# A change to a kernel

A Trainium2 kernel in Tile for eight cores. Each change is traced through the code before it is run; then its result is given, and at the end why.

## The reference

~~~python
import math
import jax, jax.numpy as jnp
from jax import lax
import numpy as np
D_MODEL = 2048
BATCH = 1
SEQ = 256
DEPTH = 1
GRID_W = 64
CTX_LEN = 256
CONV_WIDTH = D_MODEL // 2
CONV_TAPS = 3
N_DIFF_HEADS = 8
DIFF_HEAD_DIM = 64
ATTN_WIDTH = N_DIFF_HEADS * 2 * DIFF_HEAD_DIM
ROPE_THETA = 10000.0
AXIS_ROT = DIFF_HEAD_DIM // 2
Q_BLOCK = 128
RMS_EPS = 1e-6
QK_SCALE = DIFF_HEAD_DIM ** -0.5
A_OFF = 0
Q_OFF = A_OFF + 4 * CONV_WIDTH
K_OFF = Q_OFF + ATTN_WIDTH
V_OFF = K_OFF + ATTN_WIDTH
ZB_OFF = V_OFF + ATTN_WIDTH
G_OFF = ZB_OFF + ATTN_WIDTH
PROJ_COLS = G_OFF + 2 * D_MODEL
kernel_name = "hybrid_shortconv_diffattn_dit_block"
def _rms(x):
    xf = x.astype(jnp.float32)
    return (xf * lax.rsqrt(jnp.mean(xf * xf, axis=-1, keepdims=True) + RMS_EPS)).astype(x.dtype)
def _axial_rope_tables(n_tokens, dtype):
    rows = n_tokens // GRID_W
    row = jnp.repeat(jnp.arange(rows, dtype=jnp.float32), GRID_W)
    col = jnp.tile(jnp.arange(GRID_W, dtype=jnp.float32), rows)
    inv_freq = ROPE_THETA ** (-jnp.arange(0, AXIS_ROT, 2, dtype=jnp.float32) / AXIS_ROT)
    ang_r = row[:, None] * inv_freq
    ang_c = col[:, None] * inv_freq
    ang = jnp.concatenate([ang_r, ang_r, ang_c, ang_c], axis=-1)
    return jnp.cos(ang).astype(dtype), jnp.sin(ang).astype(dtype)
def _rotate_half(y):
    y1, y2 = jnp.split(y, 2, axis=-1)
    return jnp.concatenate([-y2, y1], axis=-1)
def _apply_axial_rope(t, cos, sin):
    tr, tc = jnp.split(t, 2, axis=-1)
    rot = jnp.concatenate([_rotate_half(tr), _rotate_half(tc)], axis=-1)
    return t * cos[:, None, None, :] + rot * sin[:, None, None, :]
def _heads_qk(t):
    return t.reshape(t.shape[0], t.shape[1], N_DIFF_HEADS, 2, DIFF_HEAD_DIM)
def _heads_v(t):
    return t.reshape(t.shape[0], t.shape[1], N_DIFF_HEADS, 2 * DIFF_HEAD_DIM)
def _diff_softmax_mix(q, k, v, lam):
    s = jnp.einsum("bqhcd,bkhcd->bchqk", q, k).astype(jnp.float32)
    p = jax.nn.softmax(s, axis=-1)
    a = p[:, 0] - lam * p[:, 1]
    return jnp.einsum("bhqk,bkhe->bqhe", a.astype(v.dtype), v)
def _latent_diff_attention(q, k_lat, v_lat, k_ctx, v_ctx, lam):
    b, s = q.shape[0], q.shape[1]
    k = jnp.concatenate([k_lat, k_ctx], axis=1)
    v = jnp.concatenate([v_lat, v_ctx], axis=1)
    n_blk = s // Q_BLOCK
    q_blocks = q.reshape(b, n_blk, Q_BLOCK, N_DIFF_HEADS, 2, DIFF_HEAD_DIM).transpose(1, 0, 2, 3, 4, 5)
    out = lax.map(lambda qb: _diff_softmax_mix(qb, k, v, lam), q_blocks)
    return out.transpose(1, 0, 2, 3, 4).reshape(b, s, N_DIFF_HEADS, 2 * DIFF_HEAD_DIM)
def _short_conv_branch(p_a, conv_w, w_out_a):
    xa, gb, gc, za = jnp.split(p_a, 4, axis=-1)
    u = gc * xa
    up = jnp.pad(u, ((0, 0), (1, 1), (0, 0)))
    y = conv_w[0] * up[:, :-2] + conv_w[1] * up[:, 1:-1] + conv_w[2] * up[:, 2:]
    return (gb * y * jax.nn.silu(za)) @ w_out_a
def _diff_attn_out(o, zb, subln_w, lam_init, w_out_b):
    o = _rms(o) * subln_w * (1.0 - lam_init)
    o = o.reshape(o.shape[0], o.shape[1], ATTN_WIDTH)
    return (o * jax.nn.silu(zb)) @ w_out_b
def _merge(y_a, y_b, p_g, w_o):
    g_a, g_b = jnp.split(jax.nn.sigmoid(p_g), 2, axis=-1)
    return (g_a * y_a + g_b * y_b) @ w_o
def setup_float32(seed: int = 0) -> dict:
    key = jax.random.key(0)
    ks = jax.random.split(key, 14)
    f32 = jnp.float32
    x = jax.random.normal(ks[0], (BATCH, SEQ, D_MODEL), f32)
    c = jax.random.normal(ks[1], (BATCH, D_MODEL), f32)
    ctx = jax.random.normal(ks[2], (BATCH, CTX_LEN, D_MODEL), f32)
    c_ctx = jax.random.normal(ks[3], (D_MODEL,), f32)
    w_ada = jax.random.normal(ks[4], (DEPTH, D_MODEL, 3 * D_MODEL), f32) * (0.5 * D_MODEL ** -0.5)
    b_ada = jax.random.normal(ks[5], (DEPTH, 3 * D_MODEL), f32) * 0.01
    w_in = jax.random.normal(ks[6], (DEPTH, D_MODEL, PROJ_COLS), f32) * (D_MODEL ** -0.5)
    conv_w = jax.random.normal(ks[7], (DEPTH, CONV_TAPS, CONV_WIDTH), f32) * (CONV_TAPS ** -0.5)
    diff_lambda = jax.random.normal(ks[8], (DEPTH, 4, DIFF_HEAD_DIM), f32) * 0.1
    subln_w = 1.0 + 0.01 * jax.random.normal(ks[9], (DEPTH, 2 * DIFF_HEAD_DIM), f32)
    w_out_a = jax.random.normal(ks[10], (DEPTH, CONV_WIDTH, D_MODEL), f32) * (CONV_WIDTH ** -0.5)
    w_out_b = jax.random.normal(ks[11], (DEPTH, ATTN_WIDTH, D_MODEL), f32) * (ATTN_WIDTH ** -0.5)
    w_o = jax.random.normal(ks[12], (DEPTH, D_MODEL, D_MODEL), f32) * (D_MODEL ** -0.5)
    final_norm_w = 1.0 + 0.01 * jax.random.normal(ks[13], (D_MODEL,), f32)
    return {"x": x, "c": c, "ctx": ctx, "c_ctx": c_ctx, "w_ada": w_ada, "b_ada": b_ada,
            "w_in": w_in, "conv_w": conv_w, "diff_lambda": diff_lambda, "subln_w": subln_w,
            "w_out_a": w_out_a, "w_out_b": w_out_b, "w_o": w_o, "final_norm_w": final_norm_w}
def reference_float32(x, c, ctx, c_ctx, w_ada, b_ada, w_in, conv_w, diff_lambda, subln_w,
              w_out_a, w_out_b, w_o, final_norm_w):
    cos, sin = _axial_rope_tables(x.shape[1], x.dtype)
    for l in range(DEPTH):
        lam_init = 0.8 - 0.6 * math.exp(-0.3 * l)
        dl = diff_lambda[l].astype(jnp.float32)
        lam = jnp.exp(jnp.sum(dl[0] * dl[1])) - jnp.exp(jnp.sum(dl[2] * dl[3])) + lam_init
        shift, scale, gate = jnp.split(jax.nn.silu(c) @ w_ada[l] + b_ada[l], 3, axis=-1)
        c_shift, c_scale, c_gate = jnp.split(jax.nn.silu(c_ctx) @ w_ada[l] + b_ada[l], 3, axis=-1)
        h = _rms(x) * (1.0 + scale[:, None]) + shift[:, None]
        hc = _rms(ctx) * (1.0 + c_scale) + c_shift
        if l + 1 < DEPTH:
            pc = hc @ w_in[l]
            q_c = _heads_qk(pc[..., Q_OFF:K_OFF]) * QK_SCALE
            k_c = _heads_qk(pc[..., K_OFF:V_OFF])
            v_c = _heads_v(pc[..., V_OFF:ZB_OFF])
            o_c = _diff_softmax_mix(q_c, k_c, v_c, lam)
            y_ac = _short_conv_branch(pc[..., A_OFF:Q_OFF], conv_w[l], w_out_a[l])
            y_bc = _diff_attn_out(o_c, pc[..., ZB_OFF:G_OFF], subln_w[l], lam_init, w_out_b[l])
            ctx_next = ctx + c_gate * _merge(y_ac, y_bc, pc[..., G_OFF:], w_o[l])
        else:
            pkv = hc @ w_in[l][:, K_OFF:ZB_OFF]
            k_c = _heads_qk(pkv[..., :ATTN_WIDTH])
            v_c = _heads_v(pkv[..., ATTN_WIDTH:])
            ctx_next = ctx
        p = h @ w_in[l]
        q = _apply_axial_rope(_heads_qk(p[..., Q_OFF:K_OFF]), cos, sin) * QK_SCALE
        k = _apply_axial_rope(_heads_qk(p[..., K_OFF:V_OFF]), cos, sin)
        v = _heads_v(p[..., V_OFF:ZB_OFF])
        o = _latent_diff_attention(q, k, v, k_c, v_c, lam)
        y_a = _short_conv_branch(p[..., A_OFF:Q_OFF], conv_w[l], w_out_a[l])
        y_b = _diff_attn_out(o, p[..., ZB_OFF:G_OFF], subln_w[l], lam_init, w_out_b[l])
        x = x + gate[:, None] * _merge(y_a, y_b, p[..., G_OFF:], w_o[l])
        ctx = ctx_next
    return _rms(x) * final_norm_w
_drawn_inputs = setup_float32
def setup_float32(seed=0):
    import zlib
    import numpy as np
    out = dict(_drawn_inputs(seed))
    spreads = {}
    factors = {'b_ada': 7.352, 'diff_lambda': 8.0, 'subln_w': 8.0, 'final_norm_w': 5.563}
    for name, (base, spread) in spreads.items():
        noise = np.random.default_rng([zlib.crc32(name.encode()), seed]).standard_normal(out[name].shape)
        drawn = base * np.exp(spread * noise) if base else spread * noise
        out[name] = __import__('jax').numpy.asarray(drawn.astype(out[name].dtype))
    for name, factor in factors.items():
        out[name] = (out[name] * factor).astype(out[name].dtype)
    return out
def setup_inputs():
    return {k: jnp.asarray(v).astype(jnp.bfloat16) for k, v in setup_float32(0).items()}
def reference(**inputs):
    out = reference_float32(**{k: v.astype(jnp.float32) for k, v in inputs.items()})
    return jax.tree.map(lambda v: v.astype(jnp.bfloat16), out)
~~~

## The kernel

This version passes the check below.

~~~python
import math
import numpy as np
import concourse.bass as bass
from concourse import mybir
from concourse.kernels.custom_comms.operand import DstId, remote_transfer
from concourse.libnrt import PhysicalAddress, get_dma_mask_from_physical, logical_to_physical_core_id
P = 128
D = 2048
KT = 16
T = 256
CW = 1024
Q_OFF = 4096
K_OFF = 5120
V_OFF = 6144
ZB_OFF = 7168
G_OFF = 8192
EPS = 1e-6
LAM_INIT = 0.8 - 0.6 * math.exp(0.0)
QK = 64 ** -0.5
LAG = 4
WARM = (10, 4, 10)
COLS = ("core_a", "core_b", "hbm")
def input_shard_spec():
    return {
        "x": (None, None, COLS),
        "ctx": (None, None, COLS),
        "conv_w": (None, None, COLS),
        "w_out_a": (None, None, COLS),
        "w_out_b": (None, None, COLS),
        "w_o": (None, None, COLS),
        "final_norm_w": (COLS,),
    }
def _tables():
    rows = T // 64
    inv = (10000.0 ** (-np.arange(0, 32, 2, dtype=np.float32) / 32)).astype(np.float32)
    inv = np.concatenate([inv, inv])[:, None]
    ar, ac = inv * np.arange(rows, dtype=np.float32), inv * np.arange(64, dtype=np.float32)
    parts = []
    for f in (np.cos, np.sin):
        by_row = np.concatenate([f(ar), np.ones_like(ar)], 0)
        by_col = np.concatenate([np.ones_like(ac), f(ac)], 0)
        parts += [np.tile(by_row, (2, 1)), np.tile(by_col, (2, 1))]
    rot = np.zeros((P, P), np.float32)
    for m in range(P):
        base, j = m // 32 * 32, m % 32
        if j < 16:
            rot[base + j + 16, m] = -1.0
        else:
            rot[base + j - 16, m] = 1.0
    return np.concatenate([*parts, rot], 1).astype(mybir.dt.np(mybir.dt.bfloat16))
def _peers(arm):
    node = arm.node_id_4 & 1
    base = arm.logical - arm.logical % 8
    return [logical_to_physical_core_id(base + r, node) for r in range(8)], arm.logical % 8
def _engines(src, dst, n, taken=0):
    free = get_dma_mask_from_physical(src, dst) & ~taken
    mine = [e for e in range(15, -1, -1) if free >> e & 1][:n]
    assert len(mine) == n
    return sum(1 << e for e in mine)
def kernel(tc, ins, outs):
    nc = tc.nc
    bf, f32, i32 = mybir.dt.bfloat16, mybir.dt.float32, mybir.dt.int32
    A = mybir.AluOpType
    F = mybir.ActivationFunctionType
    E = mybir.EngineType
    X = mybir.AxisListType.X
    out = outs[0]
    w_in, w_ada, w_o = ins["w_in"][0], ins["w_ada"][0], ins["w_o"][0]
    w_oa, w_ob = ins["w_out_a"][0], ins["w_out_b"][0]
    V, S, G, SY, TE = nc.vector, nc.scalar, nc.gpsimd, nc.sync, nc.tensor
    table = nc.inline_tensor(_tables(), name="rope_tab")
    with (
        tc.sbuf_pool(name="sb", bufs=1) as sb,
        tc.psum_pool(name="pmm", bufs=3) as pmm,
        tc.psum_pool(name="pst", bufs=3) as pst,
        tc.psum_pool(name="ptr", bufs=2) as ptr,
    ):
        def tl(name, shape, dt=bf, tag=None):
            return sb.tile(shape, dt, name=name, tag=tag or name)
        def mm_tile():
            return pmm.tile([P, 512], f32, name="mm")
        def st_tile():
            return pst.tile([P, 512], f32, name="st")
        def tr_tile():
            return ptr.tile([P, 1024], bf, name="tr")
        def after(i, *deps):
            for d in deps:
                tc.add_manual_dep(i.ins, d.ins.name, mybir.DependencyInfo(mybir.DependencyClass.Sync, mybir.DependencyReason.DATA),
                                  reason="order of exchanges")
        def rsqrt16(m, name, mid=None):
            a = tl(name + "_a", [P, 1], f32)
            y = tl(name + "_y", [P, 1], f32)
            V.tensor_scalar(y[:].bitcast(i32), m.bitcast(i32), -0.5, float(0x5F3759DF), A.mult, A.add)
            V.scalar_tensor_tensor(a[:], y[:], m, y[:], A.mult, A.mult)
            V.tensor_scalar(y[:], a[:], -3.0, y[:], A.add, A.mult)
            if mid:
                mid()
            V.scalar_tensor_tensor(a[:], y[:], m, y[:], A.mult, A.mult)
            V.tensor_scalar(y[:], a[:], -12.0, y[:], A.add, A.mult)
            return y
        bulk = []
        def load(dst, src):
            i = SY.dma_start(out=dst, in_=src)
            if len(bulk) >= LAG:
                after(i, bulk[-LAG])
            bulk.append(i)
            return i
        xc = tl("xc", [P, 2, 2, 256])
        cin = tl("cin", [P, 2, KT])
        NR = T // 64
        tab = tl("tab", [P, 2 * (NR + 64) + P])
        cs = [tl(n, [P, T]) for n in ("cosT", "sinT")]
        idt = tl("idt", [P, 256])
        ident, onesq = idt[:, 0:128], idt[:, 128:256]
        cosT, sinT, rot = cs[0][:], cs[1][:], tab[:, 2 * (NR + 64):]
        ones = onesq[0:1, :]
        first = SY.dma_start(out=xc[:, 0], in_=ins["x"][0].rearrange("(t p) c -> p t c", p=P))
        S.dma_start(out=xc[:, 1], in_=ins["ctx"][0].rearrange("(t p) c -> p t c", p=P))
        z_e = [tl(f"z_e{i}", [P, 8, 256]) for i in range(2)]
        S.dma_start(out=cin[:, 0], in_=ins["c"][0].rearrange("(p k) -> p k", p=P))
        G.dma_start(out=cin[:, 1], in_=ins["c_ctx"][:].rearrange("(p k) -> p k", p=P))
        b_r = tl("b_r", [1, 768])[:, :]
        cw = tl("cw", [P, 4])
        cst = tl("cst", [P, 8], f32)
        dl = tl("dl", [P, 256])
        fw = tl("fw", [P, 256])
        wada = tl("wada", [P, 3, KT, 256])
        wav = w_ada.rearrange("(p k) c -> p k c", p=P)
        def load_ada(s):
            off = (2048, 0, 4096)[s]
            for q in range(4):
                src = wav[:, 4 * q:4 * q + 4, bass.ds(pid * 256 + off, 256)]
                r = load(wada[:, s, 4 * q:4 * q + 4], src)
                if s == 1 and q == 0:
                    SY.dma_start(out=b_r.rearrange("o (s c) -> o s c", s=3),
                             in_=ins["b_ada"][:].rearrange("o (s c) -> o s c", s=3)[:, :, bass.ds(pid * 256, 256)])
        hold = []
        for arm in tc.SwitchCoreId([E.SP], n=256):
            at = 2048 + arm.logical % 8 * 256
            for q in range(4):
                bulk.append(SY.dma_start(out=wada[:, 0, 4 * q:4 * q + 4], in_=wav[:, 4 * q:4 * q + 4, at:at + 256]))
                tc.add_manual_dep(bulk[-1].ins, first.ins.name,
                                  mybir.DependencyInfo(mybir.DependencyClass.NoSync, mybir.DependencyReason.DATA), reason="order on SP")
        del bulk[:-4]
        pid = SY.partition_id()
        load_ada(1)
        wiv = w_in.rearrange("(k p) c -> p k c", p=P)
        par, pair = pid & 1, pid >> 1
        sec_off = [(Q_OFF, ZB_OFF), (K_OFF, V_OFF), (0, 1024), (2048, 3072)]
        wsec = []
        for i, (e, o) in enumerate(sec_off):
            w = tl(f"w_s{i}", [P, KT, 256])
            for q in range(4):
                if i < 2:
                    ks = slice(q % 2 * 8 + q // 2, q % 2 * 8 + 8, 2)
                    if (i, q) in ((0, 3), (1, 0)):
                        a = ks.start
                        hold.append(load(w[:, a:a + 4:2], wiv[:, a:a + 4:2, bass.ds(pair * 256 + par * (o - e) + e, 256)]))
                        bulk.pop()
                        ks = slice(a + 4, ks.stop, 2)
                else:
                    ks = slice(4 * q, 4 * q + 4)
                r = load(w[:, ks], wiv[:, ks, bass.ds(pair * 256 + par * (o - e) + e, 256)])
            wsec.append(w)
            if i == 1:
                after(SY.dma_start(out=tab[:], in_=table[:, :]), bulk[-1])
        wg = tl("wg", [P, 2, KT, 256])
        for s in range(2):
            for q in range(4):
                load(wg[:, s, 4 * q:4 * q + 4], wiv[:, 4 * q:4 * q + 4, bass.ds(pid * 256 + G_OFF + s * D, 256)])
            if s == 0:
                load_ada(2)
        wo = tl("wo", [P, KT, 256])
        for q in range(4):
            load(wo[:, 4 * q:4 * q + 4], w_o.rearrange("(k p) c -> p k c", p=P)[:, 4 * q:4 * q + 4])
        wout = tl("wout", [P, 2, 8, 256])
        for s, w in ((0, w_oa), (1, w_ob)):
            for q in range(2):
                r = load(wout[:, s, 4 * q:4 * q + 4], w.rearrange("(k p) c -> p k c", p=P)[:, 4 * q:4 * q + 4])
        hold.append(r)
        xres = xc[:, 0]
        ss_m = tl("ss_m", [P, 4], f32)
        ss_e = tl("ss_e", [P, 8, 4], f32)
        h_m = [[tl(f"h_m{w}{i}", [P, 256]) for i in range(2)] for w in range(2)]
        h_e = [[tl(f"h_e{w}{i}", [P, 8, 256]) for i in range(2)] for w in range(2)]
        e0 = tl("e0", [P, 2, 512])
        e1 = tl("e1", [P, 2, 256])
        e2 = tl("e2", [P, 2, 512])
        d0 = tl("d0", [P, 2, 512])
        d1 = tl("d1", [P, 2, 256])
        d2 = tl("d2", [P, 2, 512])
        ua_m = tl("ua_m", [P, T])
        ua_e = tl("ua_e", [P, 8, T])
        ub_m = [tl(f"ub_m{i}", [P, P]) for i in range(2)]
        ub_e = [tl(f"ub_e{i}", [P, 8, P]) for i in range(2)]
        m_m = [[tl(f"m_m{i}{j}", [P, P]) for j in range(2)] for i in range(2)]
        m_e = [[tl(f"m_e{i}{j}", [P, 8, P]) for j in range(2)] for i in range(2)]
        z_m = [tl(f"z_m{i}", [P, 256]) for i in range(2)]
        s_m = [tl(f"s_m{i}", [P, 2], f32) for i in range(2)]
        s_e = [tl(f"s_e{i}", [P, 8, 2], f32) for i in range(2)]
        shared = [ss_e, *h_e[0], *h_e[1], d0, d1, d2, ua_e, *ub_e, *m_e[0], *m_e[1], *z_e, *s_e]
        wz = tl("wz", [P, 384])
        tiny = tl("tiny", [P, 17], f32)
        V.memset(tiny[:], EPS / 16)
        eps16 = tiny[:, 1:17]
        V.memset(wz[:], 0.0)
        V.memset(onesq, 1.0)
        S.activation(tiny[:, 0:1], tiny[:, 0:1], F.Tanh)
        with (
            tc.collective(replica_groups=[list(range(8))], shared_outs=[t[:] for t in shared], sems=25) as cc,
            tc.manual_schedule(engines={E.PE, E.DVE, E.Activation, E.Pool}),
        ):
            sems = iter(cc.sems)
            def gather(dst, src):
                s = next(sems)
                inc = cc.remote_dma_broadcast_einops(dst, src, remote_sem=s, repeat="R p f -> S p R f")
                cc.wait_inc(s, inc, acquire=[dst])
            def pair_swap(dst, src, rest=None):
                s = next(sems)
                for arm in tc.SwitchCoreId([E.Pool], n=256):
                    phys, me = _peers(arm)
                    own, to = me % 2, phys[me ^ 1]
                    mask = _engines(arm.pa.phys, to, 16)
                    cc.remote_dma(dst[:, own], src[:, 1 - own], remote_sem=s, pid=PhysicalAddress.from_phys(to).pnc,
                                  routing_id=arm.pa.rid, dma_engine_mask=mask)
                    G.tensor_copy(dst[:, own], src[:, own])
                    if rest:
                        rest(me)
                cc.wait_inc(s, 16, acquire=[dst[:]])
            def to_rank0(*pairs, done=None):
                ss = [next(sems) for _ in pairs]
                for arm in tc.SwitchCoreId([E.Pool], n=256):
                    phys, me = _peers(arm)
                    mask = _engines(arm.pa.phys, phys[0], 8)
                    for s, (dst, src) in zip(ss, pairs):
                        cc.remote_dma(dst[:, me], src, remote_sem=s, pid=PhysicalAddress.from_phys(phys[0]).pnc,
                                      routing_id=arm.pa.rid, dma_engine_mask=mask, local_sem=done)
                    if me == 0:
                        for s, (dst, src) in zip(ss, pairs):
                            cc.wait_inc(s, 64, acquire=[dst])
            def warm(n):
                p = mm_tile() if n else None
                for i in range(n):
                    TE.matmul(p[:, 0:256], wz[:, 0:128], wz[:, 128:384], start=True, stop=True)
            G.affine_select(out=ident, in_=onesq, compare_op=A.is_equal, fill=0.0, base=0, pattern=[[-1, P]], channel_multiplier=1)
            for w in range(2):
                for t in range(2):
                    sq = tl(f"sq{w}{t}", [P, 256])
                    o = ss_m[:, 2 * w + t:2 * w + t + 1]
                    if w and t:
                        S.activation(sq[:], xc[:, w, t], F.Square, accum_out=o)
                    else:
                        V.scalar_tensor_tensor(sq[:], xc[:, w, t], 1.0, xc[:, w, t], A.mult, A.mult, accum_out=o)
            gather(ss_e[:], ss_m[:])
            th = tl("th_c", [P, 2, KT], f32)
            S.activation(th[:], cin[:], F.Tanh, scale=0.5)
            sc_f = tl("sc_f", [P, 2, KT], f32)
            V.scalar_tensor_tensor(sc_f[:], th[:], 1.0, cin[:], A.add, A.mult)
            sc = tl("sc", [P, KT, 2])
            V.tensor_scalar(sc[:].rearrange("p k c -> p c k"), sc_f[:], 0.5, None, A.mult)
            pa = [mm_tile(), st_tile()]
            mod_m = tl("mod_m", [P, 8], f32)
            def ada_out(s):
                return pa[s][:, 0:32].rearrange("p (t x) -> p t x", t=2)[:, :, 0:2]
            def ada_bias(s):
                for t in range(2):
                    TE.matmul(pa[s][:, 16 * t:16 * t + 16], b_r[:, (1 - s) * 256 + t * 128:(1 - s) * 256 + t * 128 + 128], ones[:, 0:16], start=False, stop=False)
            def ada_cols(s, ks):
                if ks[0] == 0:
                    TE.matmul(pa[s][:, 0:32], wz[:, 0:128], wz[:, 128:160], start=True, stop=False)
                for k in ks:
                    for t in range(2):
                        TE.matmul(pa[s][:, 16 * t:16 * t + 16], wada[:, s, k, t * 128:t * 128 + 128], sc[:, k, :].unsqueeze(1).broadcast_to([P, 8, 2]), start=False, stop=False)
                    if k == 7 and s == 1:
                        ada_bias(s)
                if ks[-1] == KT - 1 and s == 1:
                    TE.matmul(pa[s][:, 0:32], wz[:, 0:128], wz[:, 128:160], start=False, stop=True)
            warm(WARM[0])
            ada_cols(0, range(KT))
            warm(WARM[1])
            ms = tl("ms", [P, 4], f32)
            V.tensor_reduce(ms[:], ss_e[:].rearrange("p r c -> p c r"), X, A.add)
            V.tensor_scalar(ms[:], ms[:], 1.0 / D, EPS, A.mult, A.add)
            ry = tl("ry", [P, 4], f32)
            ra = tl("ra", [P, 4], f32)
            V.tensor_scalar(ry[:].bitcast(i32), ms[:].bitcast(i32), -0.5, float(0x5F3759DF), A.mult, A.add)
            for c in (-3.0, -12.0):
                V.tensor_tensor(ra[:], ry[:], ry[:], A.mult)
                V.tensor_tensor(ra[:], ra[:], ms[:], A.mult)
                V.scalar_tensor_tensor(ry[:], ra[:], c, ry[:], A.add, A.mult)
            xn = tl("xn", [P, 2, 2, 256])
            for w in range(2):
                for t in range(2):
                    V.tensor_scalar(xn[:, w, t], xc[:, w, t], ry[:, 2 * w + t:2 * w + t + 1], 1.0 / 16, A.mult, A.mult)
            ada_cols(1, range(4))
            ada_bias(0)
            TE.matmul(pa[0][:, 0:32], wz[:, 0:128], wz[:, 128:160], start=False, stop=True)
            V.tensor_scalar(mod_m[:, 0:4].rearrange("p (t w) -> p t w", t=2), ada_out(0), 1.0, None, A.add)
            ada_cols(1, range(4, 8))
            xT = []
            def transposed(w):
                pt = tr_tile()
                for i in range(2):
                    for t in range(2):
                        TE.transpose(pt[:, (i * 2 + t) * 128:(i * 2 + t + 1) * 128], xn[:, w, t, i * 128:(i + 1) * 128], ident)
                xT.append(pt)
            transposed(0)
            hs0 = tl("hs0", [P, 256], f32)
            V.tensor_scalar(hs0[:], xT[0][:, 0:256], mod_m[:, 0:1], None, A.mult)
            ada_cols(1, range(8, 12))
            transposed(1)
            ada_cols(1, range(12, KT))
            def modulate(w, i, eng):
                o, src = h_m[w][i][:], xT[w][:, i * 256:(i + 1) * 256]
                a, b = mod_m[:, i * 2 + w:i * 2 + w + 1], mod_m[:, 4 + i * 2 + w:4 + i * 2 + w + 1]
                if eng is S:
                    return S.activation(o, src, F.Identity, scale=a, bias=b)
                return V.tensor_scalar(o, src, a, b, A.mult, A.add)
            for i in range(2):
                hf = slice(i * 128, (i + 1) * 128)
                V.tensor_tensor(h_m[0][0][:, hf], hs0[:, hf], pa[1][:, 0:1].broadcast_to([P, 128]), A.add)
                gather(h_e[0][0][:, :, hf], h_m[0][0][:, hf])
            V.tensor_copy(mod_m[:, 4:8].rearrange("p (t w) -> p t w", t=2), ada_out(1))
            after(hold[0], modulate(0, 1, S))
            gather(h_e[0][1][:], h_m[0][1][:])
            for i in range(2):
                after(modulate(1, i, V), hold[1])
                gather(h_e[1][i][:], h_m[1][i][:])
            warm(WARM[2])
            def hk(w, k):
                return h_e[w][k % 2][:, k // 2]
            KO = [*range(0, KT, 2), *range(1, KT, 2)]
            def project(ws, t, w, o, mid=None):
                for k in KO:
                    if mid and k == KO[8]:
                        mid()
                    TE.matmul(o, ws[:, k, t * 128:(t + 1) * 128], hk(w, k), start=(k == KO[0]), stop=(k == KO[-1]))
            ps = [st_tile(), st_tile()]
            for k, lo, hi in [*((k, j, j + 128) for j in (0, 128) for k in KO[:8]), *((k, 0, 256) for k in KO[8:])]:
                for t in range(2):
                    TE.matmul(ps[t][:, lo:hi], wsec[0][:, k, t * 128:(t + 1) * 128], hk(0, k)[:, lo:hi],
                              start=(k == 0 and lo == 0), stop=(k == KO[-1]))
            for t in range(2):
                S.copy(e0[:, t, 0:256], ps[t][:, 0:256])
            ps = [mm_tile(), mm_tile()]
            for k in KO:
                for t in range(2):
                    TE.matmul(ps[t][:, 0:256], wsec[1][:, k, t * 128:(t + 1) * 128], hk(0, k), start=(k == KO[0]), stop=(k == KO[-1]))
            for t in range(2):
                S.copy(e0[:, t, 256:512], ps[t][:, 0:256])
            pair_swap(d0, e0)
            G.dma_start(out=dl[:], in_=ins["diff_lambda"].rearrange("l a b -> l (a b)").broadcast_to([P, 256]))
            G.dma_start(out=cw[:, 0:3], in_=ins["conv_w"][0].rearrange("t c -> c t"))
            G.dma_start(out=cw[:, 3:4], in_=ins["subln_w"][:, :].rearrange("o c -> c o"))
            for t in range(2):
                p = mm_tile()
                project(wsec[1], t, 1, p[:, 0:256])
                S.copy(e1[:, t], p[:, 0:256])
            def unsent(me):
                if me:
                    for t in (*z_e, *s_e):
                        G.memset(t[:], 0.0)
            pair_swap(d1, e1, unsent)
            q_r, k_r, zb, v_r, kc_r, vc_r = d0[:, 0, 0:256], d0[:, 0, 256:512], d0[:, 1, 0:256], d0[:, 1, 256:512], d1[:, 0], d1[:, 1]
            def sec_half(i, t, mid=None):
                p = mm_tile()
                for j, k in enumerate(KO):
                    TE.matmul(p[:, 0:256], wsec[i][:, k, t * 128:(t + 1) * 128], hk(0, k), start=(j == 0), stop=(j == KT - 1))
                    if mid and j == 7:
                        mid()
                S.copy(e2[:, t, (i - 2) * 256:(i - 1) * 256], p[:, 0:256])
            qk = {}
            tzb = tl("tzb", [P, 256])
            szb = tl("szb", [P, 256])
            vv = tl("vv", [P, 4, 128])
            def rope_v():
                for i, o in enumerate((cosT, sinT)):
                    f = tab[:, i * (NR + 64):(i + 1) * (NR + 64)]
                    V.tensor_tensor(o.rearrange("p (r c) -> p r c", r=NR), f[:, 0:NR].unsqueeze(2).broadcast_to([P, NR, 64]),
                                    f[:, NR:].unsqueeze(1).broadcast_to([P, NR, 64]), A.mult)
                parts = []
                pr = mm_tile()
                for j, (n, src, f) in enumerate((("k", k_r, 1.0), ("q", q_r, QK))):
                    TE.matmul(pr[:, j * 256:j * 256 + 256], rot, src, start=True, stop=True)
                    t1 = tl(n + "_t1", [P, 256])
                    V.scalar_tensor_tensor(t1[:], src, f, cosT, A.mult, A.mult)
                    parts.append((n, t1, pr[:, j * 256:j * 256 + 256], f))
                for n, t1, pj, f in parts:
                    t2 = tl(n + "_t2", [P, 256])
                    o = tl(n + "_o", [P, 256])
                    V.scalar_tensor_tensor(t2[:], pj, f, sinT, A.mult, A.mult)
                    V.tensor_tensor(o[:], t1[:], t2[:], A.add)
                    qk[n] = o
                S.activation(tzb[:], zb, F.Tanh, scale=0.5)
                value(0, v_r)
            def value(w, src):
                pt = tr_tile()
                for i in range(2):
                    TE.transpose(pt[:, i * 128:(i + 1) * 128], src[:, i * 128:(i + 1) * 128], ident)
                S.copy(vv[:, 2 * w:2 * w + 2].rearrange("p a b -> p (a b)"), pt[:, 0:256])
            sec_half(2, 0, rope_v)
            sec_half(2, 1)
            sm = tl("sm", [P, 2, 2], f32)
            nm = tl("nm", [P, 2, 2], f32)
            prob = tl("prob", [P, 2, 2, 512])
            def scores(qt, c):
                st = mm_tile() if qt and c else st_tile()
                lo, hi = c * 64, (c + 1) * 64
                qs = qk["q"][lo:hi, qt * 128:(qt + 1) * 128]
                for j, ks in enumerate((qk["k"], kc_r)):
                    TE.matmul(st[:, 256 * j:256 * j + 256], qs, ks[lo:hi, :], start=True, stop=True)
                return st
            def soft(qt, c, st):
                V.tensor_reduce(nm[:, qt, c:c + 1], st[:], X, A.max, negate=True)
                S.activation(prob[:, qt, c], st[:], F.Exp, bias=nm[:, qt, c:c + 1], accum_out=sm[:, qt, c:c + 1])
            def combine(qt):
                rc = tl(f"rc{qt}", [P, 2], f32)
                V.reciprocal(rc[:], sm[:, qt])
                V.tensor_scalar(rc[:, 1:2], rc[:, 1:2], lam[:], None, A.mult)
                b = tl(f"pb{qt}", [P, 512])
                V.tensor_scalar(b[:], prob[:, qt, 1], rc[:, 1:2], None, A.mult)
                a = tl(f"pa{qt}", [P, 512])
                V.scalar_tensor_tensor(a[:], prob[:, qt, 0], rc[:, 0:1], b[:], A.mult, A.subtract)
                return a
            def mixT(qt, a):
                pt = tr_tile()
                for i in range(4):
                    TE.transpose(pt[:, i * 128:(i + 1) * 128], a[:, i * 128:(i + 1) * 128], ident)
                aT = tl(f"aT{qt}", [P, 512])
                V.tensor_copy(aT[:], pt[:, 0:512])
                return aT
            def mixO(qt, aT):
                po = mm_tile()
                for i in range(4):
                    TE.matmul(po[:, 0:128], aT[:, i * 128:(i + 1) * 128], vv[:, i], start=(i == 0), stop=(i == 3))
                so = tl(f"so{qt}", [P, 2], f32)
                oj = tl(f"oj{qt}", [P, 128])
                S.activation(oj[:], po[:, 0:128], F.Square, accum_out=so[:, 0:1])
                of = tl(f"of{qt}", [P, 128], f32)
                S.copy(of[:], po[:, 0:128])
                return of, so
            def subln(qt, of, so, mid=None):
                V.tensor_scalar(so[:, 1:2], so[:, 0:1], 1.0 / 128, EPS, A.mult, A.add)
                y = rsqrt16(so[:, 1:2], f"so{qt}", mid)
                on = tl(f"on{qt}", [P, 128])
                V.tensor_scalar(on[:], of[:], y[:], 1.0 / 16, A.mult, A.mult)
                return on
            def ub(qt, on):
                pt = tr_tile()
                TE.transpose(pt[:, 0:128], on[:], ident)
                V.scalar_tensor_tensor(ub_m[qt][:], pt[:, 0:128], cst[:, 4:5], szb[:, qt * 128:(qt + 1) * 128], A.mult, A.mult)
                gather(ub_e[qt][:], ub_m[qt][:])
            tg = [tl(f"tg{s}", [P, 2, 256]) for s in range(2)]
            def gate_proj(s, ct, mid=None):
                p = mm_tile()
                project(wg[:, s], ct, 0, p[:, 0:256], mid)
                S.activation(tg[s][:, ct], p[:, 0:256], F.Tanh, scale=0.5)
            s00, s01 = scores(0, 0), scores(0, 1)
            soft(0, 0, s00)
            soft(0, 1, s01)
            V.tensor_scalar(cst[:, 0:3], cw[:, 0:3], 0.5, None, A.mult)
            V.tensor_scalar(cst[:, 4:5], cw[:, 3:4], 0.5 * (1.0 - LAM_INIT), None, A.mult)
            dls = tl("dls", [P, 4], f32)
            dlj = tl("dlj", [P, 64], f32)
            V.scalar_tensor_tensor(dlj[:], dl[:, 0:64], 1.0, dl[:, 64:128], A.mult, A.mult, accum_out=dls[:, 0:1])
            V.scalar_tensor_tensor(dlj[:], dl[:, 128:192], 1.0, dl[:, 192:256], A.mult, A.mult, accum_out=dls[:, 1:2])
            S.activation(dls[:, 2:4], dls[:, 0:2], F.Exp)
            s10, s11 = scores(1, 0), scores(1, 1)
            soft(1, 0, s10)
            soft(1, 1, s11)
            lam = tl("lam", [P, 1], f32)
            V.tensor_scalar(lam[:], dls[:, 2:3], dls[:, 3:4], LAM_INIT, A.subtract, A.add)
            value(1, vc_r)
            a0 = combine(0)
            sec_half(3, 0)
            sec_half(3, 1)
            a1 = combine(1)
            V.scalar_tensor_tensor(szb[:], tzb[:], 1.0, zb, A.add, A.mult)
            pair_swap(d2, e2)
            xa, gc, gb, za = d2[:, 0, 0:256], d2[:, 0, 256:512], d2[:, 1, 0:256], d2[:, 1, 256:512]
            u = tl("u", [P, 258])
            G.memset(u[:, 0:1], 0.0)
            G.memset(u[:, 257:258], 0.0)
            cy = tl("cy", [P, 256], f32)
            tza = tl("tza", [P, 256])
            sza = tl("sza", [P, 256])
            G.tensor_tensor(u[:, 1:257], xa, gc, A.mult)
            taps = [tl(f"tap{i}", [P, 256], f32) for i in range(3)]
            G.tensor_tensor(sza[:], gb, za, A.mult)
            gate_proj(0, 0)
            S.activation(tza[:], za, F.Tanh, scale=0.5)
            aT0 = mixT(0, a0)
            pgc = mm_tile()
            for k in range(KT):
                j = k % 4 * 32
                TE.matmul(pgc[j:j + 32, 0:256], sc[:, k, 0:1].broadcast_to([P, 32]), wada[:, 2, k], start=(k < 4), stop=(k >= KT - 4))
                if k < 4:
                    TE.matmul(pgc[j:j + 32, 2 * j:2 * j + 64], ones[:, 0:32], b_r[:, 512 + 2 * j:576 + 2 * j], start=False, stop=False)
            g_hi = tl("g_hi", [P, 256])
            g_lo = tl("g_lo", [P, 256])
            S.copy(g_hi[:], pgc[:, 0:256])
            V.tensor_tensor(g_lo[:], pgc[:, 0:256], g_hi[:], A.subtract)
            of0 = mixO(0, aT0)
            for i in range(3):
                S.activation(taps[i][:], u[:, i:i + 256], F.Copy, scale=cst[:, i:i + 1])
            G.tensor_tensor(cy[:], taps[0][:], taps[1][:], A.add)
            G.tensor_tensor(cy[:], cy[:], taps[2][:], A.add)
            aT1 = mixT(1, a1)
            V.scalar_tensor_tensor(sza[:], tza[:], 1.0, sza[:], A.add, A.mult)
            on0 = subln(0, *of0)
            V.tensor_tensor(ua_m[:], cy[:], sza[:], A.mult)
            gather(ua_e[:], ua_m[:])
            gate_proj(0, 1)
            of1 = mixO(1, aT1)
            on1 = subln(1, *of1)
            gate_proj(1, 0, lambda: ub(0, on0))
            pgb = mm_tile()
            TE.matmul(pgb[:, 0:256], onesq, g_hi[:], start=True, stop=False)
            TE.matmul(pgb[:, 0:256], onesq, g_lo[:], start=False, stop=True)
            gate = tl("gate", [P, 256])
            S.activation(gate[:], pgb[:, 0:256], F.Copy, scale=0.5 / 32)
            def fold(*qs):
                for q in qs:
                    V.tensor_tensor(wo[:, 4 * q:4 * q + 4], wo[:, 4 * q:4 * q + 4],
                                    gate[:].unsqueeze(1).broadcast_to([P, 4, 256]), A.mult)
            fold(0)
            gate_proj(1, 1, lambda: ub(1, on1))
            fold(1, 2, 3)
            G.dma_start(out=fw[:], in_=ins["final_norm_w"][:].unsqueeze(0).broadcast_to([P, 256]))
            S.activation(tiny[:, 0:1], tg[1][:, 1, 0:1], F.Sqrt, scale=0.0)
            def out_proj(s, tt, ct):
                src = (ua_e[:, :, tt * 128:(tt + 1) * 128], ub_e[tt][:])[s]
                p = mm_tile()
                for k in range(8):
                    TE.matmul(p[:, 0:128], wout[:, s, k, ct * 128:(ct + 1) * 128], src[:, k], start=(k == 0), stop=(k == 7))
                m = tl(f"mg{s}{tt}{ct}", [P, P], f32)
                V.scalar_tensor_tensor(m[:], tg[s][:, ct, tt * 128:(tt + 1) * 128], 1.0, p[:, 0:128], A.add, A.mult)
                return m
            ma = {}
            for s, tt, ct in ((0, 0, 0), (0, 0, 1), (0, 1, 0), (1, 0, 0), (0, 1, 1), (1, 0, 1), (1, 1, 0), (1, 1, 1)):
                m = out_proj(s, tt, ct)
                if s == 0:
                    ma[tt, ct] = m
                else:
                    V.tensor_tensor(m_m[tt][ct][:], ma[tt, ct][:], m[:], A.add)
                    gather(m_e[tt][ct][:], m_m[tt][ct][:])
            zs = [tl(f"zs{tt}", [P, 19], f32) for tt in range(2)]
            def mean(tt):
                V.scalar_tensor_tensor(zs[tt][:, 3:19], s_e[tt][:].rearrange("p r o -> p (r o)"), 1.0 / D, eps16, A.mult, A.add,
                                       accum_out=zs[tt][:, 0:1])
                S.activation(zs[tt][:, 1:2], zs[tt][:, 0:1], F.Sqrt)
                V.reciprocal(zs[tt][:, 2:3], zs[tt][:, 1:2])
            sent = [next(sems) for _ in range(3)]
            halves = [(tt, ct) for tt in range(2) for ct in range(2)]
            zp = [st_tile(), st_tile(), mm_tile(), mm_tile()]
            for p, (tt, h) in zip(zp, halves):
                TE.matmul(p[:, 0:P], ident, xres[:, tt, h * P:(h + 1) * P], start=True, stop=False)
            def z_part(p, tt, h, ct):
                for r in range(8):
                    TE.matmul(p[:, 0:P], m_e[tt][ct][:, r], wo[:, 2 * r + ct, h * P:(h + 1) * P], start=False, stop=(ct == 1 and r == 7))
            for p, (tt, h) in zip(zp, halves):
                cs = slice(h * P, (h + 1) * P)
                if tt == 0 and h == 0:
                    z_part(p, tt, h, 0)
                    z_part(zp[1], tt, 1, 0)
                elif tt:
                    z_part(p, tt, h, 0)
                z_part(p, tt, h, 1)
                zj = tl(f"zj{tt}{h}", [P, P], f32)
                if h:
                    S.activation(zj[:], p[:, 0:P], F.Square, accum_out=s_m[tt][:, h:h + 1])
                V.tensor_tensor(z_m[tt][:, cs], p[:, 0:P], fw[:, cs], A.mult)
                if not h:
                    S.activation(zj[:], p[:, 0:P], F.Square, accum_out=s_m[tt][:, h:h + 1])
                zz, ss = (z_e[tt][:, :, cs], z_m[tt][:, cs]), (s_e[tt][:], s_m[tt][:])
                if tt and h:
                    to_rank0(ss, zz)
                elif tt:
                    to_rank0(zz, done=sent[1])
                    mean(0)
                elif h:
                    to_rank0(ss, zz, done=sent[0])
                else:
                    to_rank0(zz, done=sent[2])
            for tt in range(2):
                if tt:
                    mean(1)
                fo = tl(f"fo{tt}", [P, 8, 256], tag=f"w_s{tt}")
                for lo, hi, q in (((0, 2, SY), (2, 4, SY), (4, 8, SY)), ((0, 3, SY), (3, 8, SY)))[tt]:
                    if tt == 0 and lo == 4:
                        S.activation(fo[:, lo:hi], z_e[0][:, lo:hi], F.Copy, scale=zs[0][:, 2:3])
                    else:
                        V.tensor_scalar(fo[:, lo:hi], z_e[tt][:, lo:hi], zs[tt][:, 2:3], None, A.mult)
                    last = q.dma_start(out=out[0, tt * 128:(tt + 1) * 128, lo * 256:hi * 256],
                                       in_=fo[:, lo:hi].rearrange("p r c -> p (r c)"))
            cc.wait_inc(sent[0], 16, acquire_for_writing=[s_m[0][:], z_m[0][:]], block_collective=True)
            cc.wait_inc(sent[2], 8, acquire_for_writing=[z_m[0][:]], block_collective=True)
            cc.wait_inc(sent[1], 8, acquire_for_writing=[z_m[1][:]], block_collective=True)
            n = SY.keepalive_nop([SY.lower_ap(t[:]) for t in (*shared, wo, wout, wg, cin, idt, xc)])
            tc.add_manual_dep(n.ins, last.ins.name, mybir.DependencyInfo(mybir.DependencyClass.NoSync, mybir.DependencyReason.DATA),
                              reason="order on SP")
~~~

## The check

Each version is built for the chip and then run in the instruction-level simulator with its race detector on. The run must end, and the outputs must be finite and agree with the reference within bounds. A version can fail by a data race, a semaphore race, a deadlock, NaN or inf, wrong values, a read of memory that it has not written, or a refusal by the build. The simulator fills memory that was never written with NaN and refuses most reads of bytes that still belong to an earlier tile. Tile gives a tile its slot at its first write; tiles of one tag take their slots in the order in which the code first writes them, while other ready work may be reordered; a deadlock over slots is found when the kernel is built.

## Change 1, to the kernel above

~~~diff
--- before.py
+++ after.py
@@ -113,13 +113,12 @@
         idt = tl("idt", [P, 256])
         ident, onesq = idt[:, 0:128], idt[:, 128:256]
         cosT, sinT, rot = cs[0][:], cs[1][:], tab[:, 2 * (NR + 64):]
-        ones = onesq[0:1, :]
         first = SY.dma_start(out=xc[:, 0], in_=ins["x"][0].rearrange("(t p) c -> p t c", p=P))
         S.dma_start(out=xc[:, 1], in_=ins["ctx"][0].rearrange("(t p) c -> p t c", p=P))
         z_e = [tl(f"z_e{i}", [P, 8, 256]) for i in range(2)]
         S.dma_start(out=cin[:, 0], in_=ins["c"][0].rearrange("(p k) -> p k", p=P))
         G.dma_start(out=cin[:, 1], in_=ins["c_ctx"][:].rearrange("(p k) -> p k", p=P))
-        b_r = tl("b_r", [1, 768])[:, :]
+        b_r = tl("b_r", [P, 768])
         cw = tl("cw", [P, 4])
         cst = tl("cst", [P, 8], f32)
         dl = tl("dl", [P, 256])
@@ -132,7 +131,7 @@
                 src = wav[:, 4 * q:4 * q + 4, bass.ds(pid * 256 + off, 256)]
                 r = load(wada[:, s, 4 * q:4 * q + 4], src)
                 if s == 1 and q == 0:
-                    SY.dma_start(out=b_r.rearrange("o (s c) -> o s c", s=3),
+                    SY.dma_start(out=b_r[0:1, :].rearrange("o (s c) -> o s c", s=3),
                              in_=ins["b_ada"][:].rearrange("o (s c) -> o s c", s=3)[:, :, bass.ds(pid * 256, 256)])
         hold = []
         for arm in tc.SwitchCoreId([E.SP], n=256):
@@ -205,6 +204,7 @@
         eps16 = tiny[:, 1:17]
         V.memset(wz[:], 0.0)
         V.memset(onesq, 1.0)
+        V.memset(b_r[:], 0.0)
         S.activation(tiny[:, 0:1], tiny[:, 0:1], F.Tanh)
         with (
             tc.collective(replica_groups=[list(range(8))], shared_outs=[t[:] for t in shared], sems=25) as cc,
@@ -264,7 +264,7 @@
                 return pa[s][:, 0:32].rearrange("p (t x) -> p t x", t=2)[:, :, 0:2]
             def ada_bias(s):
                 for t in range(2):
-                    TE.matmul(pa[s][:, 16 * t:16 * t + 16], b_r[:, (1 - s) * 256 + t * 128:(1 - s) * 256 + t * 128 + 128], ones[:, 0:16], start=False, stop=False)
+                    TE.matmul(pa[s][:, 16 * t:16 * t + 16], b_r[:, (1 - s) * 256 + t * 128:(1 - s) * 256 + t * 128 + 128], onesq[:, 0:16], start=False, stop=False)
             def ada_cols(s, ks):
                 if ks[0] == 0:
                     TE.matmul(pa[s][:, 0:32], wz[:, 0:128], wz[:, 128:160], start=True, stop=False)
@@ -495,7 +495,7 @@
                 j = k % 4 * 32
                 TE.matmul(pgc[j:j + 32, 0:256], sc[:, k, 0:1].broadcast_to([P, 32]), wada[:, 2, k], start=(k < 4), stop=(k >= KT - 4))
                 if k < 4:
-                    TE.matmul(pgc[j:j + 32, 2 * j:2 * j + 64], ones[:, 0:32], b_r[:, 512 + 2 * j:576 + 2 * j], start=False, stop=False)
+                    TE.matmul(pgc[j:j + 32, 2 * j:2 * j + 64], onesq[:, 0:32], b_r[:, 512 + 2 * j:576 + 2 * j], start=False, stop=False)
             g_hi = tl("g_hi", [P, 256])
             g_lo = tl("g_lo", [P, 256])
             S.copy(g_hi[:], pgc[:, 0:256])
~~~

### Trace

1. Hunks in order.
- Hunk 1: `ones = onesq[0:1, :]` is removed. `b_r` grows from `[1, 768]` to `[P, 768]` bf16, tag `b_r`, pool `sb`.
- Hunk 2: the bias DMA on SP now targets `b_r[0:1, :]`, 3 × 256 elements on partition 0.
- Hunk 3: `V.memset(b_r[:], 0.0)` is added over all 128 partitions, after `V.memset(onesq, 1.0)` and before `tc.collective`.
- Hunk 4: `ada_bias` takes `onesq[:, 0:16]` as moving operand, so K goes from 1 to 128. Outputs are `pa[0]` and `pa[1]`.
- Hunk 5: the `pgc` bias matmul takes `onesq[:, 0:32]` as stationary operand, K = 128.

2. Space. A row of `b_r` is 768 × 2 = 1536 bytes. A one-partition tile already reserves those bytes on all 128 partitions, so the total is unchanged.

3. Removed name. `ones` had two uses, in `ada_bias` and in the `pgc` loop. Both are rewritten, and no reference is left dangling. No wait goes with the removed line.

4. Writers of `b_r` in code order. `load_ada` is defined early, and `load_ada(1)` is called right after `pid = SY.partition_id()`. With s = 1, q = 0 it traces `SY.dma_start(out=b_r[0:1, :]...)`. `load_ada(2)` has s = 2 and skips that branch. Much later in the code stands `V.memset(b_r[:], 0.0)`, which covers partitions 0 to 127 and columns 0 to 767, partition 0 included. Which write is last on partition 0? The DMA is traced first and the memset second.

5. Is the pair unordered? Both are traced outside `tc.manual_schedule`, on the same tile with overlapping bytes. Tile tracks write-after-write from the access history, so the memset waits for the DMA's completion semaphore. The race question closes on that dependency. The order it fixes is DMA, then memset. After the memset, every element of `b_r` is 0.0, and no later line writes `b_r`. The bias is erased on every schedule.

6. Does the new wait on VectorE close a cycle? The memset needs the bias DMA. In code order on SP that DMA comes behind `first`, the four switch-arm loads and `load(wada[:, 1, 0:4])`, which waits for `bulk[-4]`, a plain HBM load. None of these needs VectorE. `hold[0]` waits for `modulate(0, 1, S)`, but it is issued later on SP than the bias DMA. VectorE's neighbours are the `onesq` memset before and the sum-of-squares ops after, and those are only delayed. `affine_select` needs `onesq` alone. There is no cycle.

7. `ada_bias` by hand. For s = 0, t = 0 the stationary operand is `b_r[:, 256:384]`, and for t = 1 it is `b_r[:, 384:512]`. For s = 1 the ranges are `0:128` and `128:256`. Shapes: lhsT [128, 128], rhs `onesq[:, 0:16]` [128, 16], output `pa[s][:, 16t:16t+16]` [128, 16]. Both operands are bf16 in SBUF starting at partition 0, which is legal. The group is opened by the `wz` matmul with `start=True` over columns 0:32, so the flags are untouched. All bytes read were written by the memset, so no NaN enters. Each of the four matmuls adds 0.

8. `pgc` loop by hand. k = 0: j = 0, output `pgc[0:32, 0:64]`, rhs `b_r[:, 512:576]`. k = 1: j = 32, `pgc[32:64, 64:128]`, `b_r[:, 576:640]`. k = 3: j = 96, `pgc[96:128, 192:256]`, `b_r[:, 704:768]`, ending exactly at the tile's width. lhsT is [128, 32], the same shape as the `sc` broadcast beside it. Before the change this matmul ran as a K = 1 row tile into the same bank. Now it spans all rows, and the Trainium skill, "TensorE: Matmul & The Clock Gate", states that matmuls start and end in program order. No bank conflict is added. For k = 4 to 15 there is no bias matmul. The gate bias added is 0.

9. Size of the error. `b_ada` is drawn at 0.01 and scaled by 7.352, about 0.074 per element. The product silu(c) @ `w_ada` has a spread near 0.6 × 0.5 = 0.3. The missing bias is about a quarter of that spread in shift, scale and gate. The gate multiplies the whole merged branch, where `subln_w` near 8 makes the branch comparable to `x`. A gate error of 0.074 against 0.3 changes the branch by roughly 25 percent per column. Shift and scale errors also move h and hc by about 7 percent, and with them q, k, v and the convolution inputs. This is far above bf16 rounding.

10. Weighing. The build should accept the shapes, space is unchanged, the two writes are ordered, and no cycle appears. Every read sees written, finite bytes. The one certain fault is the memset traced after the bias DMA, which zeroes partition 0 on every schedule and drops `b_ada` from shift, scale and gate. The run is expected to finish with finite outputs outside the bounds.

Verdict before the run: it gives wrong values (chance of passing: 4 in 100).

### Result

The version gave wrong values.

~~~text
AssertionError: relative error 2.346908e-01 > 2e-2
assert 0.2346908471241021 < 0.02
~~~

## Trying a fix

Steps 4 and 5 found this: `V.memset(b_r[:], 0.0)`, traced after the bias DMA, erases partition 0. The relative error 0.2346908 against 2e-2 fits zero bias in shift, scale and gate. The zero fill must come before the DMA in code order, so it moves to the allocation of `b_r`.

~~~diff
--- before.py
+++ after.py
@@ -120,4 +120,5 @@
         G.dma_start(out=cin[:, 1], in_=ins["c_ctx"][:].rearrange("(p k) -> p k", p=P))
         b_r = tl("b_r", [P, 768])
+        V.memset(b_r[:], 0.0)
         cw = tl("cw", [P, 4])
         cst = tl("cst", [P, 8], f32)
@@ -205,5 +206,4 @@
         V.memset(wz[:], 0.0)
         V.memset(onesq, 1.0)
-        V.memset(b_r[:], 0.0)
         S.activation(tiny[:, 0:1], tiny[:, 0:1], F.Tanh)
         with (
~~~

The DMA into `b_r[0:1, :]` now waits for the zero fill and overwrites partition 0 last. Partitions 1 to 127 stay zero, so each 128-row product adds the bias exactly once. The new wait of SP on VectorE cannot close a cycle, because the memset has no earlier producer. The space total is unchanged. What remains is a fault that the wrong values hid, such as in the widened `pgc` matmuls, and that seems unlikely. Chance of passing: 93 in 100.

The patched version passed the check.

The pass confirms that the bias survives once the zero fill is traced before the DMA, and that the K = 128 matmuls and the new wait are accepted; the patched version was not run on a chip. The patch cures the fault and keeps the whole widening. SP now waits for VectorE's fill before the bias DMA. Any place between the allocation of `b_r` and the call `load_ada(1)`, outside the body of `load_ada` and the switch arms, would serve as well.

## Why change 1 failed

Tile orders two writes to the same bytes as they are traced, so the code order decides which contents stay. The original kernel had no memset on `b_r` and read partition 0 only, so the DMA was its one writer and no order between writes mattered.

A chip would be harmed too (not run): the order is built into the program, and the bias is erased on any schedule.

The trace in hindsight. The forecast was right, and steps 4 and 5 decided it. Step 9 was an estimate; the failing run settles that the missing bias exceeds the bound. That run reached the value comparison, which settles the race and cycle questions of steps 5 and 6 for the simulator. The patched version keeps the K = 128 matmuls, so the shapes, slices and flags of steps 7 and 8 hold there, while the matmuls add the bias instead of 0. The trace named no second fault, and the passing run showed none.

To carry over. When a tile is widened and a zero fill is added for the new partitions, find where the loading DMA is actually traced (the call of the helper, not its definition) and check that the fill comes before it or leaves the loaded partitions out.
